# A change to a kernel

A Trainium2 kernel in raw Bass. Each change is traced through the code before it is run; then its result is given, and at the end why.

## The inputs

From the reference program:

~~~python
D_MODEL = 1024
BATCH = 1
SEQ = 256
DEPTH = 1
RMS_EPS = 1e-6
NEG_INF = -1e30
POOL_WIDTH = D_MODEL // 2
POOL_WINDOWS = (2, 4, 8, 16)
POOL_GROUPS = len(POOL_WINDOWS)
POOL_GW = POOL_WIDTH // POOL_GROUPS
RWKV_HEAD_DIM = 64
RWKV_WIDTH = D_MODEL // 2
RWKV_HEADS = RWKV_WIDTH // RWKV_HEAD_DIM
DECAY_LORA = 32
AAA_LORA = 32
GATE_LORA = 96
RWKV_GN_EPS = 64e-5
NSA_HEAD_DIM = 64
NSA_WIDTH = D_MODEL
NSA_HEADS = NSA_WIDTH // NSA_HEAD_DIM
NSA_KV_HEADS = 4
NSA_GROUP = NSA_HEADS // NSA_KV_HEADS
NSA_KV_WIDTH = NSA_KV_HEADS * NSA_HEAD_DIM
N_NSA_BRANCHES = 3
CMP_BLOCK = 32
CMP_STRIDE = 16
CMP_HIDDEN = 256
SLC_BLOCK = 64
N_SELECT = 8
WINDOW = 512
NSA_Q_BLOCK = 64
FORCE_BONUS = 1e3
N_BUCKETS = 32
MAX_EXACT = 16
MAX_DISTANCE = 128
N_BRANCHES = 3
POOL_COLS = POOL_WIDTH
RWKV_COLS = 3 * RWKV_WIDTH + DECAY_LORA + AAA_LORA + GATE_LORA
NSA_COLS = NSA_WIDTH + 2 * N_NSA_BRANCHES * NSA_KV_WIDTH + N_NSA_BRANCHES * NSA_HEADS
N_GROUPS = 4
EXPERTS_PER_GROUP = 8
~~~

The reference program's inputs, by name, type and shape:

~~~text
x: float32 [1, 256, 1024]
rel_bias: float32 [32, 16]
norm_mix: float32 [1, 1024]
w_in: float32 [1, 1024, 4816]
pool_w: float32 [1, 4, 128, 128]
pool_scale: float32 [1, 512]
rw_mu: float32 [1, 1696]
rw_w0: float32 [1, 512]
rw_w_up: float32 [1, 32, 512]
rw_a0: float32 [1, 512]
rw_a_up: float32 [1, 32, 512]
rw_g_up: float32 [1, 96, 512]
rw_k_k: float32 [1, 512]
rw_k_a: float32 [1, 512]
rw_r_k: float32 [1, 8, 64]
rw_gn_w: float32 [1, 512]
rw_gn_b: float32 [1, 512]
cmp_pos_k: float32 [1, 32, 64]
cmp_w1_k: float32 [1, 2048, 256]
cmp_w2_k: float32 [1, 256, 64]
cmp_pos_v: float32 [1, 32, 64]
cmp_w1_v: float32 [1, 2048, 256]
cmp_w2_v: float32 [1, 256, 64]
w_branch: float32 [1, 2048, 1024]
w_merge: float32 [1, 1024, 3072]
b_merge: float32 [1, 3072]
w_out: float32 [1, 1024, 1024]
norm_ffn: float32 [1, 1024]
w_router_grp: float32 [1, 1024, 4]
b_router_grp: float32 [1, 4]
w_router_exp: float32 [1, 1024, 32]
b_router_exp: float32 [1, 32]
w_exp_gate: float32 [1, 32, 1024, 256]
w_exp_up: float32 [1, 32, 1024, 256]
w_exp_down: float32 [1, 32, 256, 1024]
norm_final: float32 [1024]
~~~

## The kernel

This version passes the check below. Parts that the changes do not touch are left out, as marked.

~~~python
import math
from contextlib import ExitStack
import numpy as np
import concourse.bass as bass
from concourse import mybir
F32 = mybir.dt.float32
ALU = mybir.AluOpType
ACT = mybir.ActivationFunctionType
AXX = mybir.AxisListType.X
P = 128
D = 1024
S = 256
NT = S // P
KD = D // P
PW = 512
RW = 512
RH = 8
NH, NG = 16, 4
DH = 64
NCMP, CSTRIDE, CBLOCK = 15, 16, 32
NB = 32
E, EPG, NGRP = 32, 8, 4
DE = 256
CH = 64
NCH = S // CH
# ... lines 26 to 29 left out
SLOT = 2048
RING = 12
FRING = 4
# ... lines 33 to 43 left out
NFRONT = 48
GANG = 4
# ... lines 46 to 51 stand in the diff
    RWKV_STEPS += [("products", _i, 0), ("seed", _i, 0)] + [("level", _i, _n) for _n in range(5)]
    RWKV_STEPS += [("solve", _i, 0), ("local", _i, 0), ("scan", _i, 0), ("scan", _i, 1)]
# ... lines 54 to 56 left out
BEFORE = 4
DURING = BEFORE + NG + len(UNITS)
# ... lines 59 to 61 left out
def columns(parts):
    at, out = 0, {}
    for name, n in parts:
        out[name] = (at, at + n)
# ... lines 66 to 81 stand in the diff
    large = 16 + (np.log(nf / np.float32(16)) / np.float32(math.log(8)) * np.float32(16)).astype(np.int32)
    return np.where(n < 16, n, np.minimum(large, NB - 1))
def constants():
    c = np.zeros((P, NCONSTS), np.float32)
    def put(name, a):
        lo, hi = CONSTS[name]
        c[:a.shape[0], lo:hi] = a.reshape(a.shape[0], hi - lo)
    r = np.arange(P)
    put("ident", np.eye(P))
    put("headsum", (r[:, None] // DH == r[None, :] // DH) * 1.0)
    sc, tc = (r % CH)[:, None], np.arange(CH)[None, :]
    before, upto = sc < tc, sc <= tc
    put("intra", np.concatenate([before, upto, before, upto], 1) * 1.0)
    level = []
    for n in (1, 2, 4, 8, 16, 32):
        level.append((sc // (2 * n) == tc // (2 * n)) & (sc % (2 * n) < n) & (tc % (2 * n) >= n))
    put("level", np.concatenate(level, 1) * 1.0)
    dist = np.arange(384) - P
    put("onehot", np.concatenate([(np.arange(NB)[:, None] == t5_bucket(dist)[None, :]) * -1.0,
                                  np.where(dist < 0, -NEG, 0.0)[None]]))
    put("eye64", np.eye(P)[:, :DH] + np.eye(P)[:, DH:])
    w = np.array([2, 4, 8, 16])
    put("count", np.broadcast_to(1.0 / np.minimum(np.arange(16)[None] + 1, w[:, None]), (P, 4, 16)))
    put("ones", np.ones((P, P)))
    put("earlier", (r[:, None] < r[None, :]) * 1.0)
    put("neghalf", np.full((P, 8), -0.5))
    put("falling", np.broadcast_to(E - np.arange(E), (P, E)) * 1.0)
    return c
def build_layer(nc, x, params, consts, front, experts, g_final, out, bias_rows):
    ctx = ExitStack()
    with ctx:
        def sb(name, shape):
            return ctx.enter_context(nc.sbuf_tensor(name, shape, F32))
        def sem(name):
            return ctx.enter_context(nc.semaphore(name))
# ... lines 117 to 138 stand in the diff
            lo, hi = PARAMS[name]
            return par[0:rows, lo:hi]
        def cn(name, rows=P):
            lo, hi = CONSTS[name]
            return con[0:rows, lo:hi]
        ident = cn("ident")
        spare = ring[:, FRING * SLOT:RING * SLOT]
        bias = spare[:, 0:4096].rearrange("p (h m) -> p h m", h=NH)
# ... lines 147 to 150 left out
        ar = arbk[:, 0:8, :].rearrange("p c t -> p (c t)").rearrange("p (m i j t) -> p m i j t", m=4, i=2, j=2)
        bf = arbk[:, 8:12, :]
        kf = arbk[:, 12:16, :]
        kshift = yT[:, 8:16, :].rearrange("p (b g) t -> p b g t", b=2)
        btok = t1[:, 0:2, :].rearrange("p c t -> p (c t)")
        ktok = t1[:, 2:4, :].rearrange("p c t -> p (c t)")
        vrow = t2[:, 0:2, :].rearrange("p c t -> p (c t)")
        lmask = [t2[:, 2:4, :].rearrange("p c t -> p (c t)").rearrange("p (h t) -> p h t", h=RH),
                 rawf[:, 512:1024].rearrange("p (h t) -> p h t", h=RH)]
        xinv = t3[:, 0:2, :].rearrange("p c t -> p (c t)").rearrange("p (h t) -> p h t", h=RH)
        zinv = rawf[:, 0:512].rearrange("p (h t) -> p h t", h=RH)
        winv = t3[:, 2:4, :].rearrange("p c t -> p (c t)").rearrange("p (h t) -> p h t", h=RH)
# ... lines 163 to 172 left out
        xf = xcmp[:, :, :, :].rearrange("p b j n -> p (b j n)")
        gx = xf[:, 0:256]
        gy = xf[:, 256:512]
        hidT = xf[:, 1024:1280].rearrange("p (f n) -> p f n", f=2)
        kcb = xf[:, 1700:1820].rearrange("p (q n) -> p q n", q=2)
        vcb = xf[0:NCMP, 1324:1580].rearrange("p (g v) -> p g v", g=NG)
        cprob = [xf[:, lo:lo + NH * n].rearrange("p (h n) -> p h n", h=NH)
                 for lo, n in ((1580, 7), (1024, NCMP))]
        cprobT = xf[0:NCMP, 0:1024].rearrange("p (i h t) -> p i h t", i=2, h=4)
# ... lines 182 to 184 left out
        merged = arbk[:, 0:8, :]
        macc = t2[:, 0:2, :]
        mtmp = t2[:, 2:4, :]
        xn = mix[:, 0:8, :].rearrange("p c t -> p (c t)").rearrange("p (i d) -> p i d", i=2)
        arf = arbk[:, :, :].rearrange("p c t -> p (c t)")
# ... lines 190 to 195 left out
        wsel = arf[:, 3072:3328].rearrange("p (i s) -> p i s", i=2)
        wselT = arf[:, 3328:3584].rearrange("p (i t) -> p i t", i=2)
# ... lines 198 to 217 stand in the diff
        names = [
            "lead_loaded", "small_loaded", "x_loaded0", "x_loaded1", "x_again", "stored", "gfin_loaded",
# ... lines 220 to 227 left out
            "gathered", "wsel_turned", "gate_up", "hid_turned", "downed", "scattered",
            "halves_ready", "rms_in", "xn_ready", "hT_ready", "hT_odd_ready", "y_local", "xn2_ready", "raw_used", "mix_ready", "win_row", "gates_ready",
# ... lines 230 to 233 left out
            "combine_ready", "hid_ready", "moe_ready", "member_ready", "crowd_ready", "sel_ready", "wsel_ready", "dense_chain", "gath_ready",
            "ghid_ready", "summed", "final_ready", "dve_chain"]
        q = {n: sem(n) for n in names}
# ... lines 237 to 319 left out
        def gate_share(s):
            slots = DURING - BEFORE
# ... lines 322 to 330 left out
        slot = iter(range(DURING - BEFORE))
# ... lines 332 to 351 left out
        for n in range(4):
            for at, b in enumerate(BRANCHES):
                hand(f"mb{n}{b}", (3 * n + at) % 4)
# ... lines 355 to 358 left out
        before_loop = [nth(b) for b in range(8)]
# ... lines 360 to 363 left out
        def chainer(eng, own):
            count = {}
            def chain(ins, name=None, hold=True):
                name = name or own
                count[name] = count.get(name, 0) + 1
                ins.then_inc(q[name], 1)
                if hold:
                    eng.wait_ge(q[name], count[name])
            chain.count = count
            return chain
        block = ctx.enter_context(nc.Block())
        @block.sync
        def _(sp):
# ... lines 377 to 388 stand in the diff
                .then_inc(q["win_stored"], 16)
            sp.wait_ge(q["win_stored"], 16)
            sp.dma_start(bias, bass.AP(bias_rows.tensor, 1, [[1, P], [384, NH], [1, 256]]))\
                .then_inc(q["win_ready"], 16)
            with sp.Fori(1, NFRONT // FRING) as rnd:
# ... lines 394 to 406 stand in the diff
                sp.dma_start(out[i * P:(i + 1) * P, :], res[:, i, :]).then_inc(q["stored"], 16)
            sp.wait_ge(q["stored"], 16 * NT)
        @block.tensor
        def _(pe):
            def begin(name):
                b, n = plan[name]
                if n:
                    pe.wait_ge(bank_free[b], n)
# ... lines 415 to 417 left out
            def chunk(n):
                pe.wait_ge(loaded[n % FRING], 16 * (n // FRING + 1))
                return ring[:, (n % FRING) * SLOT:(n % FRING + 1) * SLOT]
# ... lines 421 to 423 left out
            def first(ins):
                if owed[0]:
                    ins.then_inc(taken, owed[0])
                    owed[0] = 0
                return ins
            def mm(o, l, r, k, n):
                return first(pe.matmul(o, l, r, start=(k == 0), stop=(k == n - 1)))
# ... lines 431 to 438 left out
            for n in range(4):
                i = n // 2
                pe.wait_ge(q["xn_ready"], i + 1)
                if n == 0:
                    pe.wait_ge(q["lead_loaded"], 32)
# ... lines 444 to 463 left out
            pe.wait_ge(q["small_loaded"], 32)
# ... lines 465 to 545 left out
            def early(step):
# ... lines 547 to 549 left out
                ts = slice(i * P, (i + 1) * P)
# ... lines 551 to 607 left out
            def late(step):
# ... lines 609 to 611 left out
                ts = slice(i * P, (i + 1) * P)
# ... lines 613 to 692 left out
            def products(i, pair):
                obank = [begin(f"A{i}{pair}{p}") for p in range(2)]
                for mm_ in range(2):
                    m = 2 * pair + mm_
                    for j, left in enumerate((bf, kf)):
                        for c in range(2):
                            ts = slice(i * P + 64 * c, i * P + 64 * c + 64)
# ... lines 700 to 771 left out
            slot = iter(range(DURING - BEFORE))
# ... lines 773 to 861 left out
            pe.sem_inc(taken, owed[0] + 1)
            pe.wait_ge(q["member_ready"], 1)
            o = begin("places")
            pe.matmul(o[:, 0:2 * E], cn("earlier"), member, start=True, stop=False, skip_group_check=True)
            pe.matmul(o[:, E:3 * E], cn("ones"), like(member[:, 0:1, :], [P, 2, E]), start=False, stop=False,
                      skip_group_check=True)
            end(pe.matmul(o[:, 2 * E:3 * E], cn("ones"), member[:, 1, :], start=False, stop=True,
# ... lines 869 to 882 stand in the diff
                                last = pe.matmul(bank[b][:, kk * P:(kk + 1) * P], xn[:, i, k * P:(k + 1) * P],
                                                 sel[:, i, :], start=(i == 0), stop=(i == 1))
                        last.then_inc(q["gathered"], 1)
                    pe.wait_ge(q["wsel_ready"], gang + 1)
                    for i in range(NT):
# ... lines 888 to 897 stand in the diff
                            if k and e == 0:
                                last.then_inc(taken, 1)
# ... lines 900 to 902 left out
                    for f in range(2):
                        last = pe.transpose(bank[3][:, f * P:(f + 1) * P], ghid[:, f * P:(f + 1) * P], ident)
# ... lines 905 to 939 stand in the diff
                                last = pe.matmul(bank[e][:, :], hT[:, k, i * P:(i + 1) * P], slot[k][:, e, :],
                                                 start=(k == 0), stop=(k == KD - 1))
                            last.then_inc(bank_full[e], 1)
                        for half in range(2):
                            pe.wait_ge(q["hid_ready"], gang * 8 + (4 * i + 2 * half + 2))
                            pe.wait_ge(bank_free[4 + half], gang * 2 + (before_loop[4 + half] + i))
                            for e in range(2):
                                for f in range(2):
                                    last = pe.transpose(bank[4 + half][:, (2 * e + f) * P:(2 * e + f + 1) * P],
                                                        hid[:, 2 * half + e, f * P:(f + 1) * P], ident)
                            last.then_inc(bank_full[4 + half], 1)
                        pe.wait_ge(q["hidT2_ready"], gang * 4 + (2 * i + 2))
# ... lines 952 to 958 stand in the diff
                            last.then_inc(bank_full[6 + n], 1)
                    pe.wait_ge(bank_full[7], gang * 2 + (before_loop[7] + 2))
                    pe.sem_inc(taken, GCH)
            with pe.If(most <= CAP):
# ... lines 963 to 966 left out
        def _(pool):
            pool.memset(rawf[:, :], 0.0).then_inc(q["raw_zeroed"], 1)
            pool.memset(xcmp[:, :, :, NG * NCMP:64], 0.0).then_inc(q["xcmp_zeroed"], 1)
            pool.memset(state[:, 0, :, :], 0.0).then_inc(q["state_zeroed"], 1)
            pool.wait_ge(q["lead_loaded"], 32)
            def inverse_root(n, lo, hi):
                pool.wait_ge(q["rms_in"], n + 1)
                pool.tensor_tensor(stat[:, 8 + lo:8 + hi], stat[:, lo:hi], cn("neghalf")[:, lo:hi], ALU.pow)\
# ... lines 975 to 977 left out
            pool.wait_ge(q["small_loaded"], 32)
            level = cn("level").rearrange("p (n t) -> p n t", n=6)
# ... lines 980 to 994 left out
        def _(act):
# ... lines 996 to 999 left out
            count = {}
            def give(ins, name, job):
                count[name] = count.get(name, 0) + 1
                ins.then_inc(q[name], 1)
                act.wait_ge(q[name], count[name])
                act.sem_inc(bank_free[plan[job][0]], 1)
# ... lines 1006 to 1013 left out
            act.wait_ge(q["lead_loaded"], 32)
# ... lines 1015 to 1026 left out
            for c in range(1, 7):
# ... lines 1028 to 1031 left out
                if c == 2:
                    act.wait_ge(q["mix_ready"], 1)
                    act.activation(mix[0:32, 12, :], mix[0:32, 12, :], ACT.Tanh).then_inc(q["lora_w_ready"], 1)
# ... lines 1035 to 1059 left out
            act.activation(t3[:, :, :], t3[:, :, :], ACT.Sqrt).then_inc(q["kk_root"], 1)
            act.wait_ge(q["log_ready"], 1)
            act.activation(t3[:, :, :], t2[:, :, :], ACT.Exp).then_inc(q["decay_exp"], 1)
            act.wait_ge(q["log_ready"], 2)
            act.activation(t1[:, :, :], t1[:, :, :], ACT.Exp).then_inc(q["decay_exp"], 1)
            act.activation(t2[:, :, :], t2[:, :, :], ACT.Exp, scale=-1.0).then_inc(q["decay_exp"], 1)
# ... lines 1066 to 1166 left out
            slot = iter(range(DURING - BEFORE))
            for n, (g, u) in enumerate(UNITS):
                if u == 0:
# ... lines 1170 to 1174 left out
                    gate_tanh(gates_done(next(slot) - 1))
# ... lines 1176 to 1181 left out
                late(step)
                gate_tanh(gates_done(next(slot) - 1))
# ... lines 1184 to 1199 stand in the diff
                act.wait_ge(q["root_ready"], 2 * NT + 1)
                copy(xn[:, i, :], tok[:, i, :], scale=stat[:, 8 + i:9 + i]).then_inc(q["xn2_ready"], 1)
            act.wait_ge(q["router_in"], 1)
            act.activation(rt("ge"), rt("ge"), ACT.Exp).then_inc(q["router_exp"], 1)
            act.wait_ge(q["router_in"], 2)
            act.activation(rt("w2"), rt("w2"), ACT.Exp).then_inc(q["router_exp"], 1)
# ... lines 1206 to 1212 stand in the diff
                    act.activation(gtanh, bank[2][:, 0:DE], ACT.Tanh, scale=0.5).then_inc(q["gtanh_ready"], 1)
                    act.wait_ge(q["hid_turned"], gang + 1)
                    copy(ghidT, bank[3][:, 0:2 * P].rearrange("p (f s) -> p f s", f=2)).then_inc(q["ghidT_ready"], 1)
                    for n in range(2):
                        act.wait_ge(q["downed"], gang * 2 + n + 1)
                        copy(ydown[:, n * 512:(n + 1) * 512], bank[4 + n][:, :]).then_inc(q["ydown_ready"], 1)
# ... lines 1219 to 1225 stand in the diff
                            act.activation(gsi[:, e, :], bank[e][:, 0:DE], ACT.Tanh, scale=half_root[:, i:i + 1]).then_inc(q["silu_tanh"], 1)
                        for half in range(2):
                            act.wait_ge(bank_full[4 + half], gang * 2 + (before_loop[4 + half] + i + 1))
                            copy(hidm[:, 2 * half:2 * half + 2, :, :],
                                 bank[4 + half][:, :].rearrange("p (e f t) -> p e f t", e=2, f=2))\
                                .then_inc(q["hidT2_ready"], 1)
            with act.If(most <= CAP):
# ... lines 1233 to 1236 left out
        def _(dve):
# ... lines 1238 to 1240 left out
            def tt(o, a, b, op):
                return dve.tensor_tensor(o, a, b, op)
            def ts(o, a, s1, s2, op0, op1=None):
                return dve.tensor_scalar(o, a, s1, s2, op0, op1) if op1 is not None else \
                    dve.tensor_scalar(o, a, s1, None, op0)
# ... lines 1246 to 1248 left out
            def row_roots(src, first=False):
                for i in range(NT):
                    total = stat[:, 16 + i:17 + i]
                    if first:
                        dve.wait_ge(q[f"x_loaded{i}"], 16)
                    squares(src[:, i, :], total)
# ... lines 1255 to 1261 stand in the diff
                for i in range(NT):
                    dve.wait_ge(q["root_ready"], roots[0] - NT + 1 + i)
                    chain(ts(xn[:, i, :], src[:, i, :], stat[:, 8 + i:9 + i], None, ALU.mult), "xn_ready")
            def to_hT(jobs, gain):
                for n in (0, 2):
                    i, k0 = n // 2, (n % 2) * 4
                    b0 = full(dve, f"{jobs}{n}")
                    chain(tt(hT[:, k0:k0 + 4, i * P:(i + 1) * P], b0[:, :].rearrange("p (k t) -> p k t", k=4),
                             like(pr(gain)[:, k0:k0 + 4, None], [P, 4, P]), ALU.mult), "hT_ready")
                    dve.sem_inc(bank_free[plan[f"{jobs}{n}"][0]], 1)
            normalise(tok, first=True)
            dve.wait_ge(q["lead_loaded"], 32)
            to_hT("xT", "g_mix")
            for lo, hi, name in ((0, 4, "w0"), (4, 8, "a0"), (8, 32, "b_merge")):
                ins = ts(halves[:, lo:hi], pr(name), 0.5, None, ALU.mult)
                chain(ins, "halves_ready" if name == "b_merge" else None)
            def shift(rows, c, j, tiles):
                r_ = raw[rows, c % 2, j, :]
                chain(tt(mix[rows, tiles, :], r_[:, :, 0:S], r_[:, :, 1:S + 1], ALU.subtract))
                for k in range(tiles.stop - tiles.start):
                    t = tiles.start + k
                    chain(stt(mix[rows, t, :], mix[rows, t, :], pr("mu")[rows, t:t + 1], r_[:, k, 1:S + 1],
# ... lines 1284 to 1287 left out
            dve.sem_inc(q["raw_used"], 1)
            dve.sem_inc(q["mix_ready"], 1)
# ... lines 1290 to 1292 left out
            dve.sem_inc(bank_free[plan["gates"][0]], 1)
# ... lines 1294 to 1296 left out
            dve.sem_inc(bank_free[plan["brow"][0]], 1)
            dve.wait_ge(q["small_loaded"], 32)
# ... lines 1299 to 1313 left out
            for c in range(1, 7):
                dve.wait_ge(q["raw_ready"], c + 1)
                shift(slice(0, P), c, slice(0, 2), slice(2 * c - 2, 2 * c))
                dve.sem_inc(q["raw_used"], 1)
# ... lines 1318 to 1329 left out
                    chain(dve.tensor_tensor_scan(t2[:, m, cs], cn("ones")[:, 0:CH], t1[:, m, cs], 0.0, ALU.mult, ALU.add),
                          hold=(m == 3 and c == 3))
# ... lines 1332 to 1338 left out
            for n in range(2):
# ... lines 1340 to 1342 left out
                dve.sem_inc(bank_free[plan[f"kk{n}"][0]], 1)
# ... lines 1344 to 1346 left out
            dve.sem_inc(q["log_ready"], 1)
            ins = tt(t1[:, :, :], t2[:, :, :], t1[:, :, :], ALU.subtract)
            chain(ins)
            dve.sem_inc(q["log_ready"], 1)
# ... lines 1351 to 1379 left out
            for n in range(2):
# ... lines 1381 to 1383 left out
                dve.sem_inc(bank_free[plan[f"poolmix{n}"][0]], 1)
            for n in range(2):
                b0 = full(dve, f"bonus{n}")
                chain(tt(mix[:, 4 + 2 * n:6 + 2 * n, :], flat(b0), mix[:, 8 + 2 * n:10 + 2 * n, :], ALU.mult))
                dve.sem_inc(bank_free[plan[f"bonus{n}"][0]], 1)
            def attended(g):
                b0 = full(dve, f"o{g}")
                chain(dve.tensor_copy(yT[:, 8 + 2 * g:10 + 2 * g, :], flat(b0)), "nsa_ready")
                dve.sem_inc(bank_free[plan[f"o{g}"][0]], 1)
            for i in range(NT):
# ... lines 1394 to 1396 left out
                first = CBLOCK - 1 + (P if i == 0 else 0)
                back = bass.AP(biasf.tensor, biasf.offset + S - 1 - first, [list(biasf.ap[0]), [S, NH], [-CSTRIDE, nc_]])
                chain(tt(cp, b0[:, 0:NH * nc_].rearrange("p (h n) -> p h n", h=NH), back, ALU.add))
                dve.sem_inc(bank_free[plan[f"cs{i}"][0]], 1)
# ... lines 1401 to 1414 left out
            def logits(g, u):
# ... lines 1416 to 1429 left out
                dve.sem_inc(bank_free[plan[f"s{g}{u}"][0]], 1)
# ... lines 1431 to 1447 left out
            def rwkv(step):
# ... lines 1449 to 1451 left out
                if kind == "products":
                    by_parity = amat.rearrange("p (m q) j t -> p m q (j t)", q=2)
                    for pair in range(2):
                        for p in range(2):
# ... lines 1456 to 1458 left out
                            dve.sem_inc(bank_free[plan[f"A{i}{pair}{p}"][0]], 1)
                elif kind == "seed":
# ... lines 1461 to 1465 left out
                    dve.wait_ge(q["z_ready"], chain.count["z_ready"])
                    dve.sem_inc(bank_free[plan[f"XZ{i}"][0]], 1)
                elif kind == "level":
# ... lines 1469 to 1474 left out
                    if n < 4:
                        dve.wait_ge(q["x_ready"], chain.count["x_ready"])
                        dve.sem_inc(bank_free[plan[f"X{i}{n}"][0]], 1)
                    dve.sem_inc(bank_free[plan[f"Z{i}{n}"][0]], 1)
                elif kind == "local":
                    for c in range(2):
# ... lines 1481 to 1483 left out
                        dve.sem_inc(bank_free[plan[f"rx{i}{c}"][0]], 1)
                    for c in range(2):
# ... lines 1486 to 1490 left out
                        dve.sem_inc(bank_free[plan[f"fc{i}{c}"][0]], 1)
                elif kind == "scan":
                    n = 2 * i + which
                    if n < NCH - 1:
# ... lines 1495 to 1498 left out
                        dve.sem_inc(bank_free[plan[f"st{i}{which}"][0]], 1)
# ... lines 1500 to 1502 left out
                elif kind == "finish":
# ... lines 1504 to 1508 left out
                    dve.sem_inc(bank_free[plan[f"gup{i}"][0]], 1)
            def group_norm(i):
                yv = ynorm.rearrange("p (m j v) -> p m j v", m=4, j=2)
                for p in range(2):
                    b0 = full(dve, f"y{i}{p}")
                    chain(dve.tensor_copy(yv[:, :, p, :], b0[:, 0:4 * DH].rearrange("p (m v) -> p m v", m=4)))
                    dve.sem_inc(bank_free[plan[f"y{i}{p}"][0]], 1)
# ... lines 1516 to 1545 left out
            for n in range(4):
                dve.wait_ge(q["gsig_ready"], 3 * n + 3)
                for at, b in enumerate(BRANCHES):
# ... lines 1549 to 1551 left out
                    dve.sem_inc(bank_free[plan[f"mb{n}{b}"][0]], 1)
# ... lines 1553 to 1557 left out
            def sum_turned(n):
# ... lines 1559 to 1561 left out
                dve.sem_inc(bank_free[plan[f"hT2{n}"][0]], 1)
            for n in range(4):
# ... lines 1564 to 1566 left out
                dve.sem_inc(bank_free[plan[f"out{n}"][0]], 1)
# ... lines 1568 to 1584 left out
            dve.sem_inc(bank_free[plan["router"][0]], 1)
            fall = cn("falling")
            def first_best(values, width, best, hot, tmp):
                shape = [P, 2, width]
# ... lines 1589 to 1594 left out
            gl, el = lg[:, :, 0:NGRP], lg[:, :, NGRP:NGRP + E]
            first_best(gl, NGRP, rt("gm"), rt("gh"), rt("tmp"))
            chain(ts(rt("gh"), rt("gh"), 1.0, 1.0e30, ALU.subtract, ALU.mult))
            el4 = el.rearrange("p i (g e) -> p i g e", g=NGRP)
            chain(tt(el4, el4, like(rt("gh")[:, :, :, None], [P, 2, NGRP, EPG]), ALU.add))
            first_best(el, E, rt("m1"), rt("h1"), rt("tmp"))
            chain(stt(el, rt("h1"), -2.0e30, el, ALU.mult, ALU.add))
            first_best(el, E, rt("m2"), rt("h2"), rt("tmp"))
            chain(tt(member, rt("h1"), rt("h2"), ALU.add), "member_ready")
            chain(tt(rt("ge"), gl, like(rt("gm")[:, :, None], [P, 2, NGRP]), ALU.subtract), "router_in")
            chain(tt(rt("w2"), rt("m2"), rt("m1"), ALU.subtract), "router_in")
            chain(dve.memset(place[:, :, :], 99.0), hold=False)
            chain(dve.memset(small[:, 112:112 + 2 * (E + GANG)], 0.0))
# ... lines 1608 to 1611 left out
            chain(dve.tensor_reduce(crowd[:, :], b0[:, 2 * E:3 * E], AXX, ALU.max), "crowd_ready")
            at = place[:, :, 0:E]
            chain(stt(at, b0[:, 0:2 * E].rearrange("p (i e) -> p i e", i=2), 99.0 - CAP, member, ALU.add, ALU.mult))
            dve.sem_inc(bank_free[plan["places"][0]], 1)
            chain(ts(at, at, -1.0, 99.0, ALU.mult, ALU.add))
            def seat(gang):
# ... lines 1618 to 1630 stand in the diff
            dve.wait_ge(q["moe_ready"], 2)
            dve.sem_inc(q["sel_ready"], 1)
            chain(dve.reciprocal(rt("w1"), rt("w1")))
            chain(ts(rt("w1"), rt("w1"), 0.5, None, ALU.mult))
            chain(tt(rt("w2"), rt("w2"), rt("w1"), ALU.mult))
            chain(tt(rt("h1"), rt("h1"), like(rt("w1")[:, :, None], [P, 2, E]), ALU.mult))
            chain(tt(rt("h2"), rt("h2"), like(rt("w2")[:, :, None], [P, 2, E]), ALU.mult))
            chain(tt(combine[:, :, 0:E], rt("h1"), rt("h2"), ALU.add), "combine_ready")
            chain(ts(stat[:, 34:36], stat[:, 8:10], 0.5, None, ALU.mult))
# ... lines 1640 to 1646 stand in the diff
                           like(pr("g_ffn")[:, 4 * b:4 * b + 4, None], [P, 4, P]), ALU.mult).then_inc(q["gath_ready"], 1)
                    dve.wait_ge(q["gtanh_ready"], gang + 1)
# ... lines 1649 to 1654 left out
                    dve.sem_inc(q["sel_ready"], 1)
                    weigh_seats(gang + 1)
                    for j in range(4):
                        n, i = j // 2, j % 2
                        dve.wait_ge(q["scattered"], gang * 4 + j + 1)
                        o = tok[:, i, n * 512:(n + 1) * 512]
                        tt(o, o, bank[6 + i][:, :], ALU.add).then_inc(q["summed"], 1)
            def dense_experts():
                loop_chain = q["dense_chain"]
                dve.wait_ge(q["wsel_ready"], 1)
                for i in range(NT):
# ... lines 1666 to 1672 stand in the diff
                            dve.wait_ge(q["silu_tanh"], gang * 8 + (4 * i + e + 1))
                            h_ = hid[:, e, :]
                            for k in range(2):
                                if k == 0:
                                    ins = stt(h_, gsi[:, e, :], 1.0, bank[e][:, 0:DE], ALU.add, ALU.mult)
                                else:
                                    ins = tt(h_, h_, bank[e][:, DE:2 * DE], ALU.mult)
                                ins.then_inc(loop_chain, 1)
# ... lines 1681 to 1687 stand in the diff
                        for n in range(2):
                            dve.wait_ge(bank_full[6 + n], gang * 2 + (before_loop[6 + n] + i + 1))
# ... lines 1690 to 1693 left out
                            dve.sem_inc(bank_free[6 + n], 1)
                    assert step == 20
            with dve.If(most <= CAP):
# ... lines 1697 to 1703 left out
            for i in range(NT):
                dve.wait_ge(q["root_ready"], roots[0] - NT + 1 + i)
                chain(stt(res[:, i, :], tok[:, i, :], stat[:, 8 + i:9 + i], gfin, ALU.mult, ALU.mult), "final_ready")
def kernel(**inputs):
# ... lines 1708 to 1712 left out
    par = np.zeros((P, NPARAMS), np.float32)
# ... lines 1714 to 1743 left out
    for c0, at, n in ((C_K, r0 + RW, 2), (C_R, r0, 2), (C_V, r0 + 2 * RW, 2), (C_KC, n0 + 1024, 1), (C_VC, n0 + 1280, 1),
                      (C_Q[0], n0, 2), (C_Q[2], n0 + 512, 2), (C_KS, n0 + 1536, 1), (C_KW, n0 + 2048, 1), (C_VS, n0 + 1792, 1),
                      (C_VW, n0 + 2304, 1), (C_POOL, 0, 2)):
# ... lines 1747 to 1776 left out
~~~

## The check

Each version is built for the chip and then run in the instruction-level simulator with its race detector on. The run must end, and the outputs must be finite and agree with the reference within bounds. A version can fail by a data race, a semaphore race, a deadlock, NaN or inf, wrong values, a read of memory that it has not written, or a refusal by the build. The simulator fills memory that was never written with NaN and refuses most reads of bytes that still belong to an earlier tile.

## Change 1, to the kernel above

~~~diff
--- before.py
+++ after.py
@@ -46,6 +46,17 @@
 NGANG = E // GANG
 CAP = 32
 GCH = 12
+NCHUNK = NGANG * GCH
+BY_NSA = (5, 8, 9, 10, 12)
+BY_RWKV = (6, 13, 14, 15, 16)
+BY_BRANCH = (4, 7, 11, 17, 18)
+EARLY = BY_NSA + BY_RWKV + BY_BRANCH
+ORDER = EARLY + tuple(range(FRING))
+NSLOT = len(ORDER)
+def slot_of(c):
+    return ORDER[c % NSLOT]
+def uses_of(c):
+    return c // NSLOT + 1 + (NFRONT // FRING if slot_of(c) < FRING else 0)
 RWKV_STEPS = []
 for _i in range(NT):
     RWKV_STEPS += [("turn", _i, 0)] + ([("finish", _i - 1, 0)] if _i else [])
@@ -66,16 +77,18 @@
         at += n
     return out, at
 PARAMS, NPARAMS = columns([
+    ("lora_up", RW), ("g_up", RW), ("pool_w", PW), ("w2_k", 2 * DH), ("w2_v", 2 * DH),
+    ("pos_k", 16), ("pos_v", 16), ("rel", NH),
     ("g_mix", 8), ("g_ffn", 8), ("mu", 14), ("w0", 4), ("a0", 4), ("k_k", 4), ("k_a", 4), ("r_k", 4),
-    ("gn_w", 4), ("gn_b", 4), ("pool_scale", 4), ("b_merge", 24),
-    ("lora_up", RW), ("g_up", RW), ("pool_w", PW), ("w2_k", 2 * DH), ("w2_v", 2 * DH),
-    ("pos_k", 16), ("pos_v", 16), ("rel", NH), ("b_router", NGRP + E)])
+    ("gn_w", 4), ("gn_b", 4), ("pool_scale", 4), ("b_merge", 24), ("b_router", NGRP + E)])
 CONSTS, NCONSTS = columns([
-    ("ident", P), ("neghalf", 8), ("headsum", P), ("intra", 4 * CH), ("level", 6 * CH),
-    ("onehot", 384), ("eye64", DH), ("count", 4 * 16), ("ones", P), ("earlier", P),
-    ("falling", E)])
-LEAD_PARAMS = PARAMS["lora_up"][0]
-LEAD_CONSTS = CONSTS["headsum"][0]
+    ("ident", P), ("neghalf", 8), ("ones", P), ("earlier", P), ("falling", E),
+    ("headsum", P), ("intra", 4 * CH), ("level", 6 * CH),
+    ("onehot", 384), ("eye64", DH), ("count", 4 * 16)])
+LEAD_PARAMS = PARAMS["g_mix"][0]
+LEAD_CONSTS = CONSTS["ones"][0]
+LATE_CONSTS = CONSTS["headsum"][0]
+NDEAD = 2 * SLOT
 def t5_bucket(dist):
     n = np.maximum(dist, 0)
     nf = np.maximum(n, 1).astype(np.float32)
@@ -117,22 +130,26 @@
         def like(ap, shape):
             return ap.to_broadcast(shape)
         ring = sb("ring", [P, RING * SLOT])
-        par = sb("par", [P, NPARAMS])
-        con = sb("con", [P, NCONSTS])
+        table = sb("table", [P, LATE_CONSTS + NDEAD + NPARAMS - LEAD_PARAMS])
+        con = table[:, 0:NCONSTS]
+        par = table[:, LATE_CONSTS + NDEAD - LEAD_PARAMS:]
+        dead = table[:, LATE_CONSTS:LATE_CONSTS + NDEAD]
         tok = sb("tok", [P, NT, D])
         hT = sb("hT", [P, KD, S])
         yT = sb("yT", [P, 16, S])
-        rawf = sb("raw", [P, 4 * (S + 1)])
-        raw = rawf[:, :].rearrange("p (b m t) -> p b m t", b=2, m=2)
+        vraw = sb("vraw", [P, 4 * S + 4 * (S + 1)])
+        rawf = vraw[:, 4 * S:]
+        raw = rawf.rearrange("p (b m t) -> p b m t", b=2, m=2)
         mix = sb("mix", [P, 14, S])
-        t1 = sb("t1", [P, 4, S])
+        t13 = sb("t13", [P, 8, S])
+        t1 = t13[:, 0:4, :]
         t2 = sb("t2", [P, 4, S])
-        t3 = sb("t3", [P, 4, S])
+        t3 = t13[:, 4:8, :]
         arbk = sb("arbk", [P, 16, S])
         xcmp = sb("xcmp", [P, 2, 16, 64])
-        vtok = sb("vtok", [P, 2, NT, 256])
+        vtok = vraw[:, 0:4 * S].rearrange("p (b i v) -> p b i v", b=2, i=NT)
         small = sb("small", [P, 256])
-        state = sb("state", [P, 2, 4, DH])
+        state = dead[:, NCONSTS - LATE_CONSTS:NCONSTS - LATE_CONSTS + 8 * DH].rearrange("p (n m v) -> p n m v", n=2, m=4)
         gate_t = sb("gate_t", [P, NT, 3 * NH])
         gates_f = raw[64:112, 0, 0, 1:S + 1]
         def pr(name, rows=P):
@@ -198,20 +215,24 @@
         place = arf[:, 3584:3584 + 2 * (E + GANG)].rearrange("p (i e) -> p i e", i=2)
         gsi = arbk[:, 8:12, :].rearrange("p c t -> p (c t)").rearrange("p (e n) -> p e n", e=GANG)
         hid = arbk[:, 12:16, :].rearrange("p c t -> p (c t)").rearrange("p (e n) -> p e n", e=GANG)
-        hidm = t1[:, :, :].rearrange("p c t -> p (c t)").rearrange("p (e f t) -> p e f t", e=GANG, f=2)
+        hidm = arbk[:, 0:4, :].rearrange("p c t -> p (c t)").rearrange("p (e f t) -> p e f t", e=GANG, f=2)
         combine = small[:, 112:112 + 2 * (E + GANG)].rearrange("p (i e) -> p i e", i=2)
         member = mix[:, 8, 0:2 * E].rearrange("p (i e) -> p i e", i=2)
         crowd = ctx.enter_context(nc.sbuf_tensor("crowd", [P, 1], mybir.dt.int32))
         halves = small[:, 192:224]
-        rtf = t3[:, :, :].rearrange("p c t -> p (c t)")
+        rtf = mix[:, 9, :]
         rt_at, _ = columns([("lg", 72), ("gh", 8), ("ge", 8), ("h1", 64), ("h2", 64), ("gm", 2), ("m1", 2), ("m2", 2),
                             ("tmp", 2), ("w1", 2), ("w2", 2)])
         def rt(name):
             lo, hi = rt_at[name]
             return rtf[:, lo:hi] if hi - lo == 2 else rtf[:, lo:hi].rearrange("p (i n) -> p i n", i=2)
-        gfin = yT[:, 0:4, :].rearrange("p c t -> p (c t)")
+        gfin = t2[:, :, :].rearrange("p c t -> p (c t)")
+        xslot = [xf, vraw[:, 0:SLOT], t13[:, :, :].rearrange("p c t -> p (c t)"), dead[:, 0:SLOT], dead[:, SLOT:2 * SLOT],
+                 yT[:, 0:8, :].rearrange("p c t -> p (c t)"), yT[:, 8:16, :].rearrange("p c t -> p (c t)")]
+        def store(n):
+            return ring[:, n * SLOT:(n + 1) * SLOT] if n < RING else xslot[n - RING]
         bank = [ctx.enter_context(nc.psum_tensor(f"bank{b}", [P, 512], F32)) for b in range(8)]
-        loaded = [sem(f"slot_loaded{s}") for s in range(RING)]
+        loaded = [sem(f"slot_loaded{s}") for s in range(NSLOT)]
         taken = sem("chunks_taken")
         bank_full = [sem(f"bank_full{b}") for b in range(8)]
         bank_free = [sem(f"bank_free{b}") for b in range(8)]
@@ -377,12 +398,12 @@
             xt = x.rearrange("(i p) d -> p i d", p=P)
             sp.dma_start(tok[:, 0, :], xt[:, 0, :]).then_inc(q["x_loaded0"], 16)
             sp.dma_start(con[:, 0:LEAD_CONSTS], consts[:, 0:LEAD_CONSTS]).then_inc(q["lead_loaded"], 16)
-            sp.dma_start(par[:, 0:LEAD_PARAMS], params[:, 0:LEAD_PARAMS]).then_inc(q["lead_loaded"], 16)
+            sp.dma_start(par[:, LEAD_PARAMS:], params[:, LEAD_PARAMS:]).then_inc(q["lead_loaded"], 16)
             sp.dma_start(tok[:, 1, :], xt[:, 1, :]).then_inc(q["x_loaded1"], 16)
             for s in range(FRING):
                 if s == FRING // 2:
                     sp.dma_start(con[:, LEAD_CONSTS:], consts[:, LEAD_CONSTS:]).then_inc(q["small_loaded"], 16)
-                    sp.dma_start(par[:, LEAD_PARAMS:], params[:, LEAD_PARAMS:]).then_inc(q["small_loaded"], 16)
+                    sp.dma_start(par[:, 0:LEAD_PARAMS], params[:, 0:LEAD_PARAMS]).then_inc(q["small_loaded"], 16)
                 sp.dma_start(ring[:, s * SLOT:(s + 1) * SLOT], front[s]).then_inc(loaded[s], 16)
             sp.wait_ge(q["win_row"], 1)
             sp.dma_start(bias_rows, arbk[0:NH, 0:2, :].rearrange("p a b -> p (a b)")[:, 0:384])\
@@ -394,13 +415,9 @@
                 for s in range(FRING):
                     sp.wait_ge(taken, rnd * FRING + (s + 1 - FRING))
                     sp.dma_start(ring[:, s * SLOT:(s + 1) * SLOT], front[rnd * FRING + s]).then_inc(loaded[s], 16)
-            for s in range(FRING):
-                sp.wait_ge(taken, NFRONT + s + 1 - FRING)
-                sp.dma_start(ring[:, s * SLOT:(s + 1) * SLOT], experts[0, s]).then_inc(loaded[s], 16)
-            with sp.Fori(1, NGANG) as gang:
-                for s in range(GCH):
-                    sp.wait_ge(taken, gang * GCH + (NFRONT - GCH + s + 1))
-                    sp.dma_start(ring[:, s * SLOT:(s + 1) * SLOT], experts[gang, s]).then_inc(loaded[s], 16)
+            for c in range(len(EARLY), NCHUNK):
+                sp.wait_ge(taken, NFRONT + 1 + c - NSLOT)
+                sp.dma_start(store(slot_of(c)), experts[c // GCH, c % GCH]).then_inc(loaded[slot_of(c)], 16)
             res = hT[:, :, :].rearrange("p c t -> p (c t)").rearrange("p (i d) -> p i d", i=2)
             for i in range(NT):
                 sp.wait_ge(q["final_ready"], i + 1)
@@ -869,14 +886,17 @@
                           skip_group_check=True), "places")
             pe.wait_ge(q["crowd_ready"], 1)
             most = pe.value_load(crowd[0:1, 0:1], min_val=0, max_val=S)
+            def weights(c):
+                pe.wait_ge(loaded[slot_of(c)], 16 * uses_of(c))
+                return store(slot_of(c))
             def gathered_experts():
-                with pe.Fori(0, NGANG) as gang:
+                for gang in range(NGANG):
                     pe.wait_ge(q["sel_ready"], gang + 1)
-                    pe.wait_ge(q["xn2_ready"], NT)
+                    if gang == 0:
+                        pe.wait_ge(q["xn2_ready"], NT)
+                        for j in range(8):
+                            pe.wait_ge(bank_free[j], before_loop[j])
                     for b in range(2):
-                        if b == 0:
-                            for j in range(8):
-                                pe.wait_ge(bank_free[j], before_loop[j])
                         for kk in range(4):
                             k = 4 * b + kk
                             for i in range(NT):
@@ -888,10 +908,9 @@
                         last = pe.transpose(bank[3][:, (2 + i) * P:(3 + i) * P], wsel[:, i, :], ident)
                     last.then_inc(q["wsel_turned"], 1)
                     for k in range(KD):
-                        pe.wait_ge(loaded[k], gang * 16 + 16 * ((NFRONT // FRING if k < FRING else 0) + 1))
                         if k % 4 == 0:
                             pe.wait_ge(q["gath_ready"], gang * 2 + (k // 4 + 1))
-                        w = ring[:, k * SLOT:(k + 1) * SLOT].rearrange("p (e n) -> p e n", e=GANG)
+                        w = weights(gang * GCH + k).rearrange("p (e n) -> p e n", e=GANG)
                         for e in range(GANG):
                             last = pe.matmul(bank[2][CAP * e:CAP * (e + 1), :], gath[:, k, CAP * e:CAP * (e + 1)],
                                              w[:, e, :], start=(k == 0), stop=(k == KD - 1))
@@ -905,35 +924,31 @@
                         if f == 0:
                             last.then_inc(taken, 1)
                     last.then_inc(q["hid_turned"], 1)
-                    for e in range(GANG):
-                        pe.wait_ge(loaded[8 + e], gang * 16 + 16)
+                    down = [weights(gang * GCH + 8 + e).rearrange("p (f d) -> p f d", f=2) for e in range(GANG)]
                     pe.wait_ge(q["ghidT_ready"], gang + 1)
                     for n in range(2):
                         for f in range(2):
                             for e in range(GANG):
-                                w = ring[:, (8 + e) * SLOT:(9 + e) * SLOT].rearrange("p (f d) -> p f d", f=2)
                                 last = pe.matmul(bank[4 + n][CAP * e:CAP * (e + 1), :], ghidT[:, f, CAP * e:CAP * (e + 1)],
-                                                 w[:, f, n * 512:(n + 1) * 512], start=(f == 0), stop=(f == 1))
+                                                 down[e][:, f, n * 512:(n + 1) * 512], start=(f == 0), stop=(f == 1))
                         last.then_inc(q["downed"], 1)
                     for j in range(4):
                         n, i = j // 2, j % 2
                         if i == 0:
                             pe.wait_ge(q["ydown_ready"], gang * 2 + n + 1)
-                        if j >= 2:
+                        if gang or j >= 2:
                             pe.wait_ge(q["summed"], gang * 4 + (j - 1))
                         last = pe.matmul(bank[6 + i][:, :], wselT[:, i, :], ydown[:, n * 512:(n + 1) * 512],
                                          start=True, stop=True)
                         last.then_inc(q["scattered"], 1)
-                    pe.wait_ge(q["scattered"], gang * 4 + 4)
-                    pe.sem_inc(taken, 4)
-                    pe.wait_ge(q["summed"], gang * 4 + 4)
+                        if j == 1:
+                            pe.wait_ge(q["scattered"], gang * 4 + 1)
+                            pe.sem_inc(taken, GANG)
             def dense_experts():
-                with pe.Fori(0, NGANG) as gang:
-                    for c in range(GCH):
-                        first = NFRONT // FRING if c < FRING else 0
-                        pe.wait_ge(loaded[c], gang * 16 + 16 * (first + 1))
+                for gang in range(NGANG):
+                    held = [weights(gang * GCH + c) for c in range(GCH)]
                     for i in range(NT):
-                        slot = [ring[:, c * SLOT:(c + 1) * SLOT].rearrange("p (e n) -> p e n", e=GANG) for c in range(8)]
+                        slot = [held[c].rearrange("p (e n) -> p e n", e=GANG) for c in range(8)]
                         for e in range(GANG):
                             pe.wait_ge(bank_free[e], gang * 2 + (before_loop[e] + i))
                             for k in range(KD):
@@ -952,7 +967,7 @@
                         for n in range(2):
                             pe.wait_ge(bank_free[6 + n], gang * 2 + (before_loop[6 + n] + i))
                             for e in range(GANG):
-                                down = ring[:, (8 + e) * SLOT:(9 + e) * SLOT].rearrange("p (f d) -> p f d", f=2)
+                                down = held[8 + e].rearrange("p (f d) -> p f d", f=2)
                                 for f in range(2):
                                     last = pe.matmul(bank[6 + n][:, :], hidm[:, e, f, :], down[:, f, n * 512:(n + 1) * 512],
                                                      start=(e == 0 and f == 0), stop=(e == GANG - 1 and f == 1))
@@ -1184,16 +1199,16 @@
             gate_tanh(gates_done(DURING - BEFORE - 1))
             act.wait_ge(q["nsa_ready"], NG)
             act.dma_start(tok[:, :, :], x.rearrange("(i p) d -> p i d", p=P)).then_inc(q["x_again"], 16)
-            def first_gang(s):
-                act.dma_start(ring[:, s * SLOT:(s + 1) * SLOT], experts[0, s]).then_inc(loaded[s], 16)
-            for s in (5, 8, 9, 10):
-                first_gang(s)
+            def early_loads(slots):
+                for s in slots:
+                    c = ORDER.index(s)
+                    act.dma_start(store(s), experts[c // GCH, c % GCH]).then_inc(loaded[s], 16)
+            early_loads(BY_NSA)
             gate_tanh(range(NEARLY, NGATE))
             act.wait_ge(q["yrw_ready"], NT)
-            first_gang(6)
+            early_loads(BY_RWKV)
             act.wait_ge(q["gated"], NGATE)
-            for s in (4, 7, 11):
-                first_gang(s)
+            early_loads(BY_BRANCH)
             act.wait_ge(q["merged_ready"], 4)
             act.dma_start(gfin, g_final).then_inc(q["gfin_loaded"], 16)
             for i in range(NT):
@@ -1206,7 +1221,7 @@
             act.wait_ge(q["crowd_ready"], 1)
             most = act.value_load(crowd[0:1, 0:1], min_val=0, max_val=S)
             def gathered_experts():
-                with act.Fori(0, NGANG) as gang:
+                for gang in range(NGANG):
                     act.wait_ge(q["wsel_turned"], gang + 1)
                     copy(wselT, bank[3][:, 2 * P:4 * P].rearrange("p (i t) -> p i t", i=2)).then_inc(q["wselT_ready"], 1)
                     act.wait_ge(q["gate_up"], gang + 1)
@@ -1219,7 +1234,7 @@
             def dense_experts():
                 half_root = stat[:, 34:36]
                 act.wait_ge(q["wsel_ready"], 1)
-                with act.Fori(0, NGANG) as gang:
+                for gang in range(NGANG):
                     for i in range(NT):
                         for e in range(GANG):
                             act.wait_ge(bank_full[e], gang * 2 + (before_loop[e] + i + 1))
@@ -1255,7 +1270,7 @@
                     roots[0] += 1
                     chain(ts(stat[:, i:i + 1], total, 1.0 / D, 1e-6, ALU.mult, ALU.add), "rms_in")
             def squares(row, total, at=0, hold=True):
-                o = t1[:, :, :].rearrange("p c t -> p (c t)")[:, at:at + row.shape[-1]]
+                o = mix[:, 10:14, :].rearrange("p c t -> p (c t)")[:, at:at + row.shape[-1]]
                 chain(dve.tensor_tensor_reduce(o, row, row, 1.0, 0.0, ALU.mult, ALU.add, total), hold=hold)
             def normalise(src, **how):
                 row_roots(src, **how)
@@ -1618,13 +1633,13 @@
                 slots = like(cn("falling")[:, None, 0:CAP], [P, GANG, CAP])
                 for i in range(NT):
                     o = sel[:, i, :].rearrange("p (e s) -> p e s", e=GANG)
-                    tt(o, slots, like(place[:, i, bass.ds(gang * GANG, GANG)][:, :, None], [P, GANG, CAP]),
+                    tt(o, slots, like(place[:, i, gang * GANG:(gang + 1) * GANG][:, :, None], [P, GANG, CAP]),
                        ALU.is_equal).then_inc(q["moe_ready"], 1)
             def weigh_seats(gang):
                 for i in range(NT):
                     o = sel[:, i, :].rearrange("p (e s) -> p e s", e=GANG)
                     w = wsel[:, i, :].rearrange("p (e s) -> p e s", e=GANG)
-                    ins = tt(w, o, like(combine[:, i, bass.ds(gang * GANG, GANG)][:, :, None], [P, GANG, CAP]), ALU.mult)
+                    ins = tt(w, o, like(combine[:, i, gang * GANG:(gang + 1) * GANG][:, :, None], [P, GANG, CAP]), ALU.mult)
                     if i == 1:
                         ins.then_inc(q["wsel_ready"], 1)
             seat(0)
@@ -1640,7 +1655,7 @@
             weigh_seats(0)
             most = dve.value_load(crowd[0:1, 0:1], min_val=0, max_val=S)
             def gathered_experts():
-                with dve.Fori(0, NGANG) as gang:
+                for gang in range(NGANG):
                     for b in range(2):
                         dve.wait_ge(q["gathered"], gang * 2 + b + 1)
                         tt(gath[:, 4 * b:4 * b + 4, :], bank[b][:, :].rearrange("p (k s) -> p k s", k=4),
@@ -1666,7 +1681,7 @@
                     ts(combine[:, i, :], combine[:, i, :], stat[:, 8 + i:9 + i], stat[:, 8 + i:9 + i], ALU.mult, ALU.mult)\
                         .then_inc(loop_chain, 1)
                 dve.wait_ge(loop_chain, NT)
-                with dve.Fori(0, NGANG) as gang:
+                for gang in range(NGANG):
                     step = 0
                     for i in range(NT):
                         for e in range(GANG):
@@ -1681,7 +1696,7 @@
                                 step += 1
                                 dve.wait_ge(loop_chain, gang * 20 + (NT + step))
                             dve.sem_inc(bank_free[e], 1)
-                            ts(h_, h_, combine[:, i, bass.ds(gang * GANG + e, 1)], None, ALU.mult).then_inc(q["hid_ready"], 1)
+                            ts(h_, h_, combine[:, i, gang * GANG + e:gang * GANG + e + 1], None, ALU.mult).then_inc(q["hid_ready"], 1)
                         for half in range(2):
                             dve.wait_ge(q["hidT2_ready"], gang * 4 + (2 * i + half + 1))
                             dve.sem_inc(bank_free[4 + half], 1)
~~~

### Trace

1. The hunks, in order.
- Schedule: NCHUNK 96, EARLY (15 slots), ORDER, NSLOT, `slot_of`, `uses_of`.
- PARAMS and CONSTS are reordered; new LEAD/LATE offsets and NDEAD.
- Allocations: `table` holds con, par, dead and state; `vraw` holds vtok and raw; `t13` holds t1 and t3.
- `hidm` moves to arbk 0:4, `rtf` to mix 9, `gfin` to t2. `xslot`/`store` are new, and `loaded` has 19 semaphores.
- SP: lead and small DMAs swap param halves; a static chunk loop replaces the gang loop.
- PE: `weights(c)`, static gangs, changed `summed`/`scattered`/`taken` waits, dense `held`.
- ACT: early loads in three groups, static gangs.
- DVE: `squares` scratch moves to mix 10:14; `bass.ds` becomes plain slices.

2. Columns. The small params total 1536+256+32+16 = 1840 = LEAD_PARAMS. The lead ones are 8+8+14+20+12+24+36 = 122, so NPARAMS = 1962. Consts: ident and neghalf end at 136 = LEAD_CONSTS; ones, earlier and falling end at 424 = LATE_CONSTS; NCONSTS = 1704. `table` is 424+4096+122 = 4642 wide. `par` starts at 2680, so its small part is 2680:4520 and its lead part 4520:4642. `dead` is 424:4520 and state is 1704:2216. None of these live parts overlap. Pool's zero memset of state lies outside both DMA destinations.

3. Are lead readers still served? b_merge, w0, a0, g_mix and mu are in `par[:, LEAD_PARAMS:]`, counted by `lead_loaded`; neghalf is below 136. Ones, earlier and falling arrive with the second consts DMA under `small_loaded`. The printed readers of ones (the scan), falling and earlier come after `wait_ge(q["small_loaded"], 32)` on DVE and PE.

4. Space. Words: 24576 ring + 4642 + 2048 tok + 2048 hT + 4096 yT + 2052 vraw + 3584 mix + 2048 t13 + 1024 t2 + 4096 arbk + 2048 xcmp + 256 small + 96 gate_t = 52614, or 210456 bytes, plus 4 for crowd. The Trainium skill's SBUF page puts usable space at about 208 KiB, leaving about 2,400. The sum was 52150 words before, so the growth is 1856 bytes. It fits.

5. Slot map. ORDER is 5,8,9,10,12,6,13,14,15,16,4,7,11,17,18,0,1,2,3: 19 distinct entries, and `store` covers 12 ring plus 7 extra. `vraw[:, 0:2048]` is within 2052; both dead slots, t13, both yT halves and xf are 2048 wide.

6. Do SP waits match releases? c=15 waits 48+1+15-19 = 45 for slot 0, as before; c=18 waits 48. c=19 reuses slot 5 and waits 49, the release of gang 0's chunk 0. A middle one, c=57, waits 87, the release of chunk 38. c=95 waits 125, below the final 144. PE releases seven with k=1..7, one on the first ghid transpose, and four after the first scatter: 12 per gang. Dense adds GCH per gang; gang 1 needs c=19..23, waits 49..53, and gets 60. No cycle.

7. Load counts. Slot 0, c=15: `uses_of` gives 1+12 = 13, a threshold of 208; slot 0 had twelve front loads. Slot 5, c=19: 2, so 32. A slot's later DMA is issued only after its earlier chunk is released, so two loads cannot jointly meet one wait.

8. Can `sem_inc(taken, GANG)` run too early? At j=1 PE waits `scattered >= gang*4+1`. The TensorE page says matmuls complete in program order, so scatter 0 complete means every down matmul is complete. Those four slots are free.

9. The removed end-of-gang waits were `scattered gang*4+4` and `summed gang*4+4`. Gang 1, j=0 now waits `summed` 3: bank 6's last reader was gang 0, j=2, so that is exact. j=1 waits 4, covering bank 7. j=2 waits 5 and j=3 waits 6. DVE's add on tok at gang 1, j=0 follows scatter 5, issued after sum 3, so sum 1 has landed; the other j hold likewise. Gang 7, j=3 waits 30, which is its own j=1 sum.

10. wselT, ydown and bank 3 across gangs: ACT rewrites wselT after `wsel_turned` gang+1, whose transposes follow the old scatters on PE; ydown waits `downed`, also behind them. Bank 0's gather waits `sel_ready`. Bank 2 and the gtanh path sit partly in omitted lines, and their gang ordering did not depend on the removed waits as far as printed.

11. Early loads. `BY_NSA` puts slot 12 on xcmp after `nsa_ready` 4; DVE has copied all four o banks, so printed kcb/vcb/cprob use is over. `BY_RWKV` overwrites vtok, raw, t1, t3, the late consts, state and small params after `yrw_ready` 2. Poolmix, bonus and gup are earlier in DVE order. `BY_BRANCH` overwrites yT after `gated` NGATE. The increments of `gated` are omitted; twelve gates match twelve mb jobs, each consumed after its matmuls have read yT.

12. New homes after those loads. gfin in t2 lands after `merged_ready` 4, when macc and mtmp are spent. rtf needs 228 words of mix 9's 256; member is mix 8 and xn mix 0:8. hidm in arf 0:1024 is disjoint from gsi (2048:3072) and hid (3072:4096), and ACT's dense path first waits `wsel_ready`.

13. `squares` writes mix 10:14. For row_roots, 1024 words at at=0 fit. At the first call mix 10:14 is not yet written and `chain` holds; at later calls its old contents are spent in the printed lines. Does group_norm call `squares` with `at` and `hold=False`? Then mix 10:12 would be written while bonus's operand `mix[8:12]`, seemingly v, may still await the second tile's turn. Lines 1516-1545 are omitted, so this stays open.

14. Slices and legality. `place[:, i, 32:36]` at gang+1=8 lies within E+GANG=36, and combine has the same width. Views of `table`, `vraw` and `t13` are plain column views with the partition in dim 0.

15. Weighing. Chunk counts, releases, bank handovers and space all close. The riskiest new access is the load of chunks over yT, closed as printed by `act.wait_ge(q["gated"], NGATE)`; the leftover doubt is mix 10:14 scratch in an omitted caller, a possible race or wrong value. The forecast is a pass.

Verdict before the run: it passes the check (chance of passing: 76 in 100).

### Result

The version passed the check. It also gave the right result on a Trainium2 chip.

## Why change 1 passed

A near version failed with a data race:

~~~text
RaceCondition: Single-core race (core 0)
WRITE(table) without proper synchronization with prior op READ(table) which is PE instruction #2025, but this WRITE is only synchronized with PE instructions through #2024. The current op is SDMA packets on HWDGE queue of SP (qSPDynamicHW) engines 0,1,2,3,4,5,6,7,8,9,10,11,12,13,14,15 (#68 on engine 0).
Prior Instruction I-2932 :  PE Matmult out=[dt.float32@bank5_set:[[512, 32], [1, 512]]] in=[dt.float32@table_set+936:[[4642, 128], [1, 512]], dt.float32@arbk_set+2560:[[4096, 128], [1, 32]]] start_tensor_calc=True stop_tensor_calc=False tile_size=(128, 32) tile_position=(0, 0) 
[cut]
~~~

From that version to this one:

~~~diff
--- before.py
+++ after.py
@@ -942,5 +942,6 @@
                                          start=True, stop=True)
                         last.then_inc(q["scattered"], 1)
-                        if j == 0:
+                        if j == 1:
+                            pe.wait_ge(q["scattered"], gang * 4 + 1)
                             pe.sem_inc(taken, GANG)
             def dense_experts():
~~~

The likeliest break is the early release of the four down-projection slots. The old code waited for `scattered` at `gang * 4 + 4` before `pe.sem_inc(taken, 4)`. The new code keeps `pe.wait_ge(q["scattered"], gang * 4 + 1)` before `pe.sem_inc(taken, GANG)`. Scatter 0 is issued after every down matmul, and the Trainium skill's TensorE page says matmuls complete in program order, so its increment proves all 16 are done.

The near version incremented after issuing scatter 0. Its only earlier evidence was `ydown_ready`, which covers bank 4, not bank 5. The PSUM page states the deciding rule: a sequencer instruction waits for dispatch, not completion.

The message fits. PE #2025 reads `table` at 936 = 424 + 512, the n = 1, f = 0 quarter of slot 15, into bank 5 at tile position (0, 0). That is gang 0's chunk 8, e = 0. Its successor in the slot is chunk 27, which SP issues at `taken` 49 + 27 - 19 = 57. Gang 0 reaches 56 after its ghid transpose and 60 with the early increment, so the load could overwrite weights still being read. Synchronisation through #2024 is likely bank 4's last matmul.

The trace in hindsight. The forecast was right. Step 8 decided it, tying `scattered >= gang*4+1` to ordered matmul completion, though it did not say that a bare increment fires at dispatch. The sums recount: 52614 words, 210456 bytes, chunk 57 waiting for 87, and the last `summed` wait of 30. Step 10 on bank 2, step 11 on `gated` and step 13 on `squares` rested on left-out lines. The pass settles those doubts for the simulator's race detector, and the right values on the chip agree. Step 15 ranked the yT load as riskiest, while the near version's failure lay at step 8's release.

To carry over. When a slot release by a separate `sem_inc` is moved earlier on the PE queue, check that a wait or an explicit drain before it covers the last matmul that reads the slot, since dispatch of later work or a wait for an earlier bank does not.
